# A change to a kernel

A Trainium2 kernel in Tile. Each change is traced through the code before it is run; then its result is given, and at the end why.

## The inputs

From the reference program:

~~~python
D_MODEL = 1024
BATCH = 1
SEQ = 2048
DEPTH = 1
ATT_HEADS = 8
ATT_KV_HEADS = 2
ATT_HEAD_DIM = 128
ATT_GROUP = ATT_HEADS // ATT_KV_HEADS
ROPE_THETA = 500000.0
ROPE_FRACTION = 4
IDX_HEADS = 4
IDX_DIM = 64
TOPK_MAX = 256
Q_BLOCK = 128
SSM_EXPAND = 2
SSM_D_INNER = SSM_EXPAND * D_MODEL
SSM_HEAD_DIM = 64
SSM_HEADS = SSM_D_INNER // SSM_HEAD_DIM
SSM_GROUPS = 4
SSM_STATE = 128
SSM_CONV = 4
SSM_CHUNK = 128
N_BRANCHES = 2
EPS = 1e-6
ATT_Q_DIM = ATT_HEADS * ATT_HEAD_DIM
ATT_KV_DIM = ATT_KV_HEADS * ATT_HEAD_DIM
ATT_ROT_DIM = ATT_HEAD_DIM // ROPE_FRACTION
IDX_ROT_DIM = IDX_DIM // ROPE_FRACTION
SSM_CONV_DIM = SSM_D_INNER + 2 * SSM_GROUPS * SSM_STATE
IN_SPLITS = (ATT_Q_DIM, ATT_KV_DIM, ATT_KV_DIM, ATT_Q_DIM, IDX_HEADS * IDX_DIM, IDX_DIM, IDX_HEADS,
             SSM_D_INNER, SSM_CONV_DIM, SSM_HEADS, N_BRANCHES * D_MODEL)
IN_DIM = sum(IN_SPLITS)
kernel_name = "hybrid_dsa_mamba2_gated_block"
_drawn_inputs = setup_inputs
def setup_inputs(seed: int = 0) -> dict:
    key = jax.random.key(seed)
    ks = jax.random.split(key, 24)
    nrm = jax.random.normal
    f32 = jnp.float32
    dt0 = jnp.exp(jax.random.uniform(ks[14], (DEPTH, SSM_HEADS), dtype=f32)
                  * (np.log(0.1) - np.log(0.001)) + np.log(0.001))
    return {
        "x": nrm(ks[0], (BATCH, SEQ, D_MODEL), f32),
        "c": nrm(ks[1], (BATCH, D_MODEL), f32),
        "positions": jnp.broadcast_to(jnp.arange(SEQ, dtype=jnp.int32)[None, :], (BATCH, SEQ)),
        "ada_w": nrm(ks[2], (DEPTH, D_MODEL, 3 * D_MODEL), f32) * (0.5 * D_MODEL ** -0.5),
        "ada_b": nrm(ks[3], (DEPTH, 3 * D_MODEL), f32) * 0.01,
        "norm_g": 1.0 + 0.1 * nrm(ks[4], (DEPTH, D_MODEL), f32),
        "w_in": nrm(ks[5], (DEPTH, D_MODEL, IN_DIM), f32) * D_MODEL ** -0.5,
        "q_norm_g": 1.0 + 0.1 * nrm(ks[6], (DEPTH, ATT_HEAD_DIM), f32),
        "k_norm_g": 1.0 + 0.1 * nrm(ks[7], (DEPTH, ATT_HEAD_DIM), f32),
        "idx_k_ln_g": 1.0 + 0.1 * nrm(ks[8], (DEPTH, IDX_DIM), f32),
        "idx_k_ln_b": 0.01 * nrm(ks[9], (DEPTH, IDX_DIM), f32),
        "conv_w": nrm(ks[10], (DEPTH, SSM_CONV, SSM_CONV_DIM), f32) * SSM_CONV ** -0.5,
        "conv_b": 0.01 * nrm(ks[11], (DEPTH, SSM_CONV_DIM), f32),
        "dt_bias": dt0 + jnp.log(-jnp.expm1(-dt0)),
        "a_log": jnp.log(jax.random.uniform(ks[12], (DEPTH, SSM_HEADS), f32, 1.0, 16.0)),
        "d_skip": 1.0 + 0.1 * nrm(ks[13], (DEPTH, SSM_HEADS), f32),
        "ssm_norm_g": 1.0 + 0.1 * nrm(ks[15], (DEPTH, SSM_D_INNER), f32),
        "w_branch_att": nrm(ks[16], (DEPTH, ATT_Q_DIM, D_MODEL), f32) * ATT_Q_DIM ** -0.5,
        "w_branch_ssm": nrm(ks[17], (DEPTH, SSM_D_INNER, D_MODEL), f32) * SSM_D_INNER ** -0.5,
        "w_out": nrm(ks[18], (DEPTH, D_MODEL, D_MODEL), f32) * D_MODEL ** -0.5,
    }
def setup_inputs(seed=0):
    import zlib
    import numpy as np
    out = dict(_drawn_inputs(seed))
    spreads = {}
    factors = {'ada_b': 8.0,
     'q_norm_g': 8.0,
     'k_norm_g': 8.0,
     'idx_k_ln_g': 8.0,
     'idx_k_ln_b': 42.59,
     'conv_b': 8.0,
     'd_skip': 5.792,
     'ssm_norm_g': 3.251}
    for name, (base, spread) in spreads.items():
        noise = np.random.default_rng([zlib.crc32(name.encode()), seed]).standard_normal(out[name].shape)
        drawn = base * np.exp(spread * noise) if base else spread * noise
        out[name] = jnp.asarray(drawn.astype(out[name].dtype))
    for name, factor in factors.items():
        out[name] = (out[name] * factor).astype(out[name].dtype)
    return out
~~~

## The kernel

This version passes the check below. Parts that the changes do not touch are left out, as marked.

~~~python
import math
from contextlib import ExitStack
import numpy as _np
import concourse.bass as bass
import concourse.tile as tile
from concourse import mybir
import concourse._compat as _compat
def _warn_once_fixed(msg, *args, **kwargs):
    pass
_compat.warn_once_per_call_stack = _warn_once_fixed
_compat.log.warn_once_per_call_stack = _warn_once_fixed
try:
    bass.log.warn_once_per_call_stack = _warn_once_fixed
except Exception:
    pass
F32 = mybir.dt.float32
F32R = mybir.dt.float32r
BF16 = mybir.dt.bfloat16
I32 = mybir.dt.int32
U8 = mybir.dt.uint8
I8 = mybir.dt.int8
AF = mybir.ActivationFunctionType
OP = mybir.AluOpType
AX = mybir.AxisListType
PSUM = bass.MemoryType.PSUM
DRAM = bass.MemoryType.DRAM
P = 128
D = 1024
KC = D // P
HD = 128
NH = 8
ROPE_HALF = 16
IH = 4
ID = 64
IDX_HALF = 8
SH = 32
SG = 4
SP = 64
EPS = 1e-6
THETA = 500000.0
BIG = 1e30
LOWEST = -3.0e38
C_Q, C_K, C_V, C_ZA = 0, 1024, 1280, 1536
C_QI, C_DT, C_G = 2560, 8004, 8036
C_ZS, C_X, C_B, C_C = 2884, 4932, 6980, 7492
def inv_freq(rot):
    return _np.power(_np.float32(THETA), -(_np.arange(0, rot, 2, dtype=_np.float32) / _np.float32(rot))).astype(_np.float32)
RATE_B = 0.4
BG_PS = dict(tr=2, bg=4)
MM_PS = dict(mm=2)
SC_T = "bg"
Q_T = "tr"
RB_T = "tr"
OUT_T = ("bg", "bg")
ATT_PS = dict(ao=1, tx=1)
TURNS = ["tr", "tr", "tx"]
RA = 1.1
ORDER = lambda n: list(range(n))
LAG = 0
ADA = 7
PK = (4.0, 4.0)
PQ = (3.8, 3.8)
PX = (2.8, 2.8)
PZ = (4.0, 4.0)
PA = (4.0, 4.0)
PG = (4.0, 3.6)
PT = 1.0
SCY = 8.0
RSX = "gpsimd"
RSI = "vector"
RSK = "vector"
RSQ = "vector"
RSS = ("vector", "vector")
PB = 0
ASB = (7, 7)
YR = ("vector", "gpsimd")
ECB = ("vector", "gpsimd")
XTB = 2
TB = (2, 2, 3)
SSDC = (3.5, 2, 2)
OUTN = (1, 1, 1, 1)
YT = 1
SEB = 2
SYB = 5
RBD = 2
ZR = "gpsimd"
XB = 2
WE = "vector"
HD_V = (8, 8)
HD_P = (0, 0)
TURN = 2
WB = 8
RAW = 3
class Layer:
    def __init__(self, ctx, tc, a, out):
        self.ctx, self.tc, self.nc, self.a, self.out = ctx, tc, tc.nc, a, out
        self.S = a["x"].shape[1]
        self.HT = self.S // 2
        self.NT = self.S // P
        self.topk = min(256, self.S // 4)
        self.dram = ctx.enter_context(tc.tile_pool(name="scratch", bufs=1, space=DRAM))
        self.const = ctx.enter_context(tc.tile_pool(name="const", bufs=1))
        self.bg, self.credit, self.done, self.ps = [], 0.0, set(), {}
        self.later = 0
    def pump(self, us):
        self.credit = min(self.credit + us * self.scale, 40.0)
        main = self.tc.cur_priority
        self.tc.cur_priority = max(self.later, main + LAG)
        while self.credit > 0 and self.bg:
            try:
                r = next(self.bg[0])
                if r == 0:
                    break
                self.credit -= r
            except StopIteration:
                self.bg.pop(0)
        self.later = self.tc.cur_priority
        self.tc.cur_priority = main
    def drain(self, key=None):
        while self.bg and (key is None or key not in self.done):
            try:
                if next(self.bg[0]) == 0:
                    raise RuntimeError("background work waits for what never comes")
            except StopIteration:
                self.bg.pop(0)
    def banks(self, ctx, name, side="left", **bufs):
        pool = ctx.enter_context(self.tc.tile_pool(name=name, bufs=1, space=PSUM, side=side))
        for tag, n in bufs.items():
            self.ps[tag] = (pool, n)
    def bank(self, tag):
        pool, n = self.ps[tag]
        return pool.tile([P, 512], F32, name=tag, tag=tag, bufs=n)
    def mm3(self, ps, sh, sl, mh, ml, start, stop):
        t = self.nc.tensor
        t.matmul(ps, sh, mh, start=start, stop=False)
        t.matmul(ps, sl, mh, start=False, stop=False)
        t.matmul(ps, sh, ml, start=False, stop=stop)
    def rsqrt(self, pool, v, n, eng, eps=EPS, scale=1.0):
        nc = self.nc
        w = pool.tile([P, n], F32, name="rs_w", tag="rs_w", bufs=2)
        i = pool.tile([P, n], I32, name="rs_i", tag="rs_i", bufs=2)
        y = pool.tile([P, n], F32, name="rs_y", tag="rs_y", bufs=3)
        s = pool.tile([P, n], F32, name="rs_s", tag="rs_s", bufs=2)
        e = getattr(nc, eng)
        e.tensor_scalar(w, v, scale, eps, op0=OP.mult, op1=OP.add)
# ... lines 146 to 157 left out
    def consts(self):
        nc, a, c = self.nc, self.a, self.const
        self.ident = c.tile([P, P], F32, name="ident")
        nc.gpsimd.memset(self.ident, 0.0)
        nc.gpsimd.affine_select(self.ident, self.ident, pattern=[[-1, P]], compare_op=OP.not_equal,
                                fill=1.0, base=0, channel_multiplier=1)
        with self.tc.tile_pool(name="cvec", bufs=1) as cp:
            v = cp.tile([KC, P], F32, name="cv")
            nc.scalar.dma_start(v, a["c"].rearrange("b (k p) -> (b k) p", p=P))
            pt = self.bank("mm")
            nc.tensor.transpose(pt[:, 0:KC], v, self.ident[0:KC, 0:KC])
            self.sc = c.tile([P, KC], F32, name="sc")
            nc.scalar.activation(self.sc, pt[:, 0:KC], AF.Silu)
        self.ones = c.tile([P, P], F32, name="ones")
        nc.gpsimd.memset(self.ones, 1.0)
        self.tri = c.tile([P, P], F32, name="tri")
        nc.gpsimd.memset(self.tri, 1.0)
        nc.gpsimd.affine_select(self.tri, self.tri, pattern=[[1, P]], compare_op=OP.is_ge,
                                fill=0.0, base=0, channel_multiplier=-1)
        self.keep = c.tile([P, P], F32, name="keep")
        nc.gpsimd.memset(self.keep, 3.3e38)
        nc.gpsimd.affine_select(self.keep, self.keep, pattern=[[-1, P]], compare_op=OP.is_ge,
                                fill=LOWEST, base=0, channel_multiplier=1)
        self.cm = c.tile([P, 2 * P], BF16, name="cm")
        nc.gpsimd.memset(self.cm, 0.0)
        nc.gpsimd.affine_select(self.cm[:, P:], self.cm[:, P:], pattern=[[-1, P]], compare_op=OP.is_ge,
                                fill=-BIG, base=0, channel_multiplier=1)
    def small_vectors(self):
        nc, a, c = self.nc, self.a, self.const
        tmp = ExitStack()
        cp = tmp.enter_context(self.tc.tile_pool(name="cols", bufs=1))
        va = cp.tile([P, P], F32, name="va")
        vb = cp.tile([P, P], F32, name="vb")
# ... lines 191 to 201 left out
        self.ca = c.tile([P, P], F32, name="ca")
        self.cb = c.tile([P, P], F32, name="cb")
# ... lines 204 to 206 left out
        def bcast(name, ap, n):
            t = c.tile([P, n], F32, name=name)
            nc.scalar.dma_start(t, ap.to_broadcast([P, n]))
            return t
# ... lines 211 to 217 left out
    def rope_tables(self):
        nc, c, NT = self.nc, self.const, self.NT
        nf = ROPE_HALF + IDX_HALF
        room = self.hpool.tile([P, KC * 512], F32R, name="h_hi", tag="h_hi", bufs=self.HT // 512)
        at = [0]
        def part(n, dt=F32):
            at[0] += n
            return room.bitcast(dt)[:, at[0] - n:at[0]]
        def table(dt=F32):
            return part(NT * nf, dt).rearrange("p (t f) -> p t f", t=NT)
# ... lines 228 to 243 left out
        self.cos = c.tile([P, NT, nf], F32, name="cos")
        self.sin = c.tile([P, NT, nf], F32, name="sin")
# ... lines 246 to 261 left out
    def mod_cols(self, pool, part, bufs, bank):
        nc = self.nc
        acc = pool.tile([P, D], F32, name="adacc", tag="adacc", bufs=1 + (bufs > 4))
        ps = self.bank(bank)
        for k in range(KC):
            w = pool.tile([P, D], F32, name="adaw", tag=f"adaw{k == KC - 1}", bufs=bufs if k < KC - 1 else 1 + (bufs > 4))
# ... lines 268 to 272 left out
        for v, col, o in ((acc, self.ones[:, 0:1], 0), (w, self.sc[:, KC - 1:KC], KC)):
# ... lines 274 to 276 left out
    def modulation(self, pool, x):
        nc, c = self.nc, self.const
        self.shift = c.tile([P, KC], F32, name="shift")
        self.amp = c.tile([P, KC], F32, name="amp")
# ... lines 281 to 285 left out
        b1 = pool.tile([P, KC], F32, name="b1")
# ... lines 287 to 291 left out
    def mod_gate(self, pool):
        nc, p = self.nc, pool
        p1, p2 = self.mod_cols(pool, 2, 3, "bg")
        g = p.tile([P, P], F32, name="gcol")
        nc.vector.memset(g, 0.0)
        nc.vector.tensor_tensor(g[:, 0:KC], p1, self.gb, op=OP.add)
        nc.vector.tensor_tensor(g[:, 0:KC], p2, g[:, 0:KC], op=OP.add)
        pt = self.bank("tr")
        nc.tensor.transpose(pt[:, 0:P], g, self.ident)
        nc.vector.tensor_copy(g[0:KC], pt[0:KC, 0:P])
        nc.sync.dma_start(self.gate_d.rearrange("b (k p) -> (b k) p", p=P), g[0:KC])
    def x_pair(self, row, on_act=False):
        nc, p = self.nc, self.xpool
        x = p.tile([P, 2, D], F32, name="x", bufs=2)
        nc.sync.dma_start(x, self.a["x"][0, row:row + 2 * P, :].rearrange("(t p) d -> p t d", p=P))
        ss = p.tile([P, 2], F32, name="ss", bufs=2)
        for t in range(2):
            junk = p.tile([P, 512], F32, name="h", bufs=3)
# ... lines 310 to 317 left out
    def h_steps(self, h, x, half, tags, keep):
# ... lines 319 to 321 left out
        for k in range(0, KC, 2):
# ... lines 323 to 327 left out
            e = p.tile([P, 512], F32, name="h", bufs=3).rearrange("p (j l) -> p j l", j=2)
# ... lines 329 to 336 left out
    def h_new(self):
        sbs = self.HT // 512
        return tuple(self.hpool.tile([P, KC, 512], F32R, name=n, tag=n, bufs=sbs) for n in ("h_hi", "h_lo"))
    def h_gen(self, s, row, tags, keep=None, on_act=False):
        x = [self.x_pair(row, on_act)]
        yield
        x.append(self.x_pair(row + 256))
        h = self.h_new()
        for half in range(2):
            yield from self.h_steps(h, x[half], half, tags, keep)
        self.h[s] = h
    def h_again(self, s, src):
        nc = self.nc
        hi, lo = h = self.h_new()
        raw = lo.bitcast(F32)
        for k in range(0, KC, 2):
            nc.sync.dma_start(raw[:, k:k + 2], src[:, k:k + 2])
        yield
        for k in range(KC):
            nc.scalar.copy(hi[:, k], raw[:, k])
            nc.vector.tensor_tensor(lo[:, k], raw[:, k], hi[:, k].bitcast(F32), op=OP.subtract)
            yield
        self.h[s] = h
    def split_w(self, raw, cols=512, pool=None):
        nc, p = self.nc, pool or self.wpool
        hi = p.tile([P, 512], F32R, name="w_hi", tag="w_hi", bufs=self.wb)
        lo = p.tile([P, 512], F32R, name="w_lo", tag="w_lo", bufs=self.wb)
        nc.scalar.copy(hi[:, :cols], raw[:, :cols])
        self.w_eng.tensor_tensor(lo[:, :cols], raw[:, :cols], hi[:, :cols].bitcast(F32), op=OP.subtract)
        return hi, lo
    def w_tok(self, segs, pool=None):
        cols = sum(n for _, n in segs)
        res = []
        for k in range(KC):
            raw = self.wpool.tile([P, 512], F32, name="w_raw", tag="w_raw", bufs=RAW)
            o = 0
            for c0, n in segs:
                self.nc.sync.dma_start(raw[:, o:o + n], self.a["w_in"][0, k * P:(k + 1) * P, c0:c0 + n])
                o += n
            hi, lo = self.split_w(raw, cols, pool)
            res.append((hi[:, :cols], lo[:, :cols]))
        return res
    def w_strip(self, c0):
        res = []
        w = self.a["w_in"][0].rearrange("(k p) c -> p k c", p=P)
        for j in range(2):
            raw = self.wpool.tile([P, 512], F32, name="w_raw", tag="w_raw", bufs=RAW)
            self.nc.sync.dma_start(raw.rearrange("p (k c) -> p k c", k=4), w[:, 4 * j:4 * j + 4, c0:c0 + P])
            hi, lo = self.split_w(raw)
            for k in range(4):
                res.append((hi[:, k * P:(k + 1) * P], lo[:, k * P:(k + 1) * P]))
        return res
    def proj_tok(self, w, t):
        cols = w[0][0].shape[1]
        ps = self.bank("mm")
        hi, lo = self.h[t // 4]
        s = slice((t % 4) * P, (t % 4 + 1) * P)
        for k in range(KC):
            self.mm3(ps[:, :cols], hi[:, k, s], lo[:, k, s], w[k][0], w[k][1], k == 0, k == KC - 1)
        return ps
    def proj_strip(self, w, s):
        ps = self.bank("mm")
        hi, lo = self.h[s]
        for k in range(KC):
            self.mm3(ps, w[k][0], w[k][1], hi[:, k], lo[:, k], k == 0, k == KC - 1)
        return ps
    def rope(self, pool, x1, x2, t0, nt, half, heads):
# ... lines 404 to 408 left out
        t1, t2 = (pool.tile([P, nt * heads * half], F32, name=n, tag=n, bufs=1).rearrange(
# ... lines 410 to 416 left out
    def indexer_inputs(self, hf, w, g, beside):
        nc, p = self.nc, self.work
        nt = self.HT // P
        if hf not in self.dt:
            self.dt[hf] = self.const.tile([P, nt, SH], F32, name=f"dt{hf}")
        if True:
            t0 = hf * nt + 4 * g
            e = p.tile([P, 4, 324], F32, name="ie", bufs=1)
# ... lines 425 to 435 left out
            qd = self.dram.tile([4 * P, 256], F32, name=f"qi{hf}_{g}")
# ... lines 437 to 439 left out
            kd = p.tile([P, 4, 2, ID], F32, name="kd", bufs=1)
            k = kd[:, :, 0]
            mu = p.tile([P, 4], F32, name="mu", bufs=2)
            var = p.tile([P, 4], F32, name="var", bufs=2)
# ... lines 444 to 460 left out
            h = p.tile([P, 512], F32R, name="kih", bufs=1)
# ... lines 462 to 464 left out
    def pieces(self, n):
        res, o = [], 0
        while n - o > 0:
            m = min(512, n - o)
            if 0 < n - o - m < 256:
                m = n - o - 256 if n - o >= 512 else m
            res.append((o, m))
            o += m
        return res
    def index_scores(self, b, sc):
        nc, p = self.nc, self.spool
        n = (b + 1) * P
        q = p.tile([P, IH, 2, ID], F32, name="iq", bufs=1)
# ... lines 478 to 483 left out
        qh = p.tile([P, 512], F32R, name="iqh", bufs=1)
        ql = p.tile([P, 512], F32R, name="iql", bufs=1)
        nc.scalar.copy(qh, ps)
        nc.vector.tensor_tensor(ql, ps, qh.bitcast(F32), op=OP.subtract)
        for o, m in self.pieces(n):
            for h in range(IH):
# ... lines 490 to 493 left out
                r = p.tile([P, 512], F32, name="relu", bufs=2)
# ... lines 495 to 503 left out
    def scores_of(self, blocks, tag):
        buf = self.spool.tile([P, 2048], F32, name="score" + tag, bufs=1)
        sc, o = [], 0
        for b in blocks:
            sc.append(buf[:, o:o + (b + 1) * P])
            o += (b + 1) * P
            yield from self.index_scores(b, sc[-1])
        return sc
    def small(self, n, dt, name):
        return self.spool.tile([P, n], dt, name=name, bufs=2)
    def count(self, sc, thr, op, cnt):
        for i, x in enumerate(sc):
            n = x.shape[1]
            junk = self.spool.tile([P, 2048], U8, name="junk", bufs=1)
            t = thr if isinstance(thr, float) else thr[:, i:i + 1]
            self.nc.vector.tensor_scalar(junk[:, :n], x, t, 0.0, op0=op, op1=OP.add, accum_out=cnt[:, i:i + 1])
# ... lines 520 to 533 left out
    def search_sign(self, sc):
# ... lines 535 to 540 left out
        def signs(thr):
            for i, x in enumerate(sc):
                n = x.shape[1]
                junk = self.spool.tile([P, 2048], I8, name="sjunk", bufs=1)
                nc.scalar.activation(junk[:, :n], x, AF.Sign, scale=-1.0, bias=thr[:, i:i + 1],
                                     accum_out=sg[:, i:i + 1])
# ... lines 547 to 581 left out
    def choose(self, blocks, sc, T):
# ... lines 583 to 589 left out
        for i, b in enumerate(blocks):
            prev = None
            t1 = tf[:, i:i + 1]
            for o in range(0, (b + 1) * P, 512):
                m = min(512, (b + 1) * P - o)
                s = sc[i][:, o:o + m]
                eq = p.tile([P, 512], F32, name="eq", bufs=1)[:, :m]
                pre = p.tile([P, 512], F32, name="pre", bufs=2)[:, :m]
                self.done.add(f"mask{b}" if o + m == (b + 1) * P else None)
                sel = p.tile([P, 512], BF16, name="sel", bufs=2)[:, :m]
# ... lines 600 to 607 left out
    def select(self, bd, ba):
        sd = yield from self.scores_of(bd, "d")
        sa = yield from self.scores_of(ba, "a")
        runs = [self.search_exact(sd)]
        cost = sum(x.shape[1] for x in sd) * 1.05e-3 + 0.14 * len(sd) + 0.3
        if ba:
            runs.append(self.search_sign(sa))
            cost += 0.3
        T = [None, None]
        live = [0, 1][:len(runs)]
        while live:
            for r in list(live):
                try:
                    next(runs[r])
                except StopIteration as e:
                    T[r] = e.value
                    live.remove(r)
            yield cost
        yield from self.choose(bd, sd, T[0])
        if ba:
            yield from self.choose(ba, sa, T[1])
    def qk_norm(self, src, t0, nt, heads, g):
        nc, p = self.nc, self.work
        ss = p.tile([P, nt * heads], F32, name="qss", tag="qss", bufs=2)
        xh = src.rearrange("p t (h d) -> p t h d", d=HD)
        for t in range(nt):
            for h in range(heads):
                junk = p.tile([P, HD], BF16, name="qjunk", tag="qjunk", bufs=1)
# ... lines 636 to 642 left out
    def kv(self, hf, w, tiles, beside=iter(())):
        nc, p = self.nc, self.work
        nt = self.HT // P
        for t in tiles:
            t0 = hf * nt + t
            ke = p.tile([P, 2, 256], F32, name="ke", bufs=1)
            vh = p.tile([P, 2, 256], F32R, name="vh", bufs=1)
            vl = p.tile([P, 2, 256], F32R, name="vl", bufs=1)
# ... lines 651 to 660 left out
            for h in range(2):
# ... lines 662 to 664 left out
                kh = p.tile([P, 256], F32R, name="kh", bufs=1)
                kl = p.tile([P, 256], F32R, name="kl", bufs=1)
# ... lines 667 to 671 left out
    def queries(self, hf):
        nc, p = self.nc, self.work
        nt = self.HT // P
        for c in range(2):
            w = self.w_tok([(C_Q + 512 * c, 512)])
            for t in range(0, nt, 2):
                qe = p.tile([P, 2, 512], F32, name="qe", bufs=2)
# ... lines 679 to 685 left out
    def z_ssm(self, hf):
        nc, p = self.nc, self.work
        nt = self.HT // P
        for c in range(4):
            w = self.w_tok([(C_ZS + 512 * c, 512)])
            for t in range(nt):
                ps = self.proj_tok(w, t)
                e = p.tile([P, 512], F32, name="ev", tag="ev", bufs=2)
                nc.scalar.activation(e, ps, AF.Silu)
                nc.scalar.dma_start(self.zs[hf][t * P:(t + 1) * P, c * 512:(c + 1) * 512], e)
                self.pump(PZ[hf])
    def strip_jobs(self, hf, kind):
        if kind == "xbc":
            return [(C_X + j * P, self.xbc_unit, (hf, j)) for j in range(24)]
        if kind == "z":
            return [(C_ZA + j * P, self.plain_unit, (j, AF.Silu, self.za[hf], PA[hf])) for j in range(8)]
        return [(C_G + j * P, self.plain_unit, (j, AF.Copy, self.gt[hf], PG[hf])) for j in range(16)]
    def strips(self, jobs):
        for c0, unit, args in jobs:
            w = self.w_strip(c0)
            for s in range(self.HT // 512):
                unit(self.proj_strip(w, s), s, *args)
    def strip_block(self, jobs, ws, s, beside=iter(())):
        for (_, unit, args), w in zip(jobs, ws):
            unit(self.proj_strip(w, s), s, *args)
            for _ in range(-(-10 // len(jobs))):
                next(beside, None)
        for _ in beside:
            pass
    def plain_unit(self, ps, s, j, func, dst, us):
        nc, p = self.nc, self.work
        e = p.tile([P, 512], F32, name="ev", tag="ev", bufs=2)
        nc.scalar.activation(e, ps, func)
        nc.scalar.dma_start(dst[j * P:(j + 1) * P, s * 512:(s + 1) * 512], e)
        self.pump(us)
    def xbc_unit(self, ps, s, hf, j):
        nc, p = self.nc, self.work
        sbs = self.HT // 512
        xr = p.tile([P, 515], F32, name="xr", bufs=2)
# ... lines 725 to 732 left out
        y = p.tile([P, 512], F32, name="cv", bufs=2)
# ... lines 734 to 742 left out
        if j < 20:
# ... lines 744 to 746 left out
            e = p.tile([P, 512], F32, name="ev", tag="ev", bufs=2)
# ... lines 748 to 752 left out
    def ssd_scalars(self, hf):
# ... lines 754 to 756 left out
        with self.tc.tile_pool(name=f"dts{hf}", bufs=1, side="right") as p:
            x = self.dt[hf].rearrange("p t h -> p (t h)")
            u = p.tile([P, m], F32, name="u")
            z = p.tile([P, m], F32, name="z")
            z2 = p.tile([P, m], F32, name="z2")
# ... lines 762 to 776 left out
            adt = p.tile([P, nt, SH], F32, name="adt")
            nc.vector.tensor_tensor(adt, self.dt[hf], self.neg_a[:, None, :].to_broadcast([P, nt, SH]), op=OP.mult)
            adt = adt.rearrange("p t h -> p (t h)")
            ps = self.bank("bg")
            nc.tensor.matmul(ps[:, :m], self.tri, adt, start=True, stop=True)
            sv = (p if hf else c).tile([P, 4, m], F32, name="sv", tag="sv", bufs=1)
            acf, ea, cd, ddf = (sv[:, i] for i in range(4))
            nc.vector.tensor_copy(acf, ps[:, :m])
            ps = self.bank("bg")
            nc.tensor.matmul(ps[:, :m], self.ones, adt, start=True, stop=True)
            nc.scalar.activation(ea, acf, AF.Exp)
            nc.scalar.activation(cd, ps[:, :m], AF.Exp)
            nc.vector.tensor_tensor(ddf, ps[:, :m], acf, op=OP.subtract)
            nc.vector.tensor_scalar(ddf, ddf, 0.0, None, op0=OP.min)
            nc.scalar.activation(ddf, ddf, AF.Exp)
            if hf:
                nc.sync.dma_start(self.sv_d, sv)
            else:
                self.sv[0] = sv
            for o in range(0, m, P):
                pt = self.bank("tr")
                nc.tensor.transpose(pt[:, :P], acf[:, o:o + P], self.ident)
                e = p.tile([P, P], F32, name="ae", bufs=2)
                nc.vector.tensor_copy(e, pt[:, :P])
                nc.sync.dma_start(self.acT[hf][o:o + P], e)
    def ssd_chunk(self, hf, c):
        first = hf == 0 and c == 0
        last = hf == 1 and c == self.HT // P - 1
        ss = self.ssd_pool.tile([P, SG], F32, name="sss", bufs=2)
        ys = []
        for g in range(SG):
            u = self.ssd_group(hf, c, g, first, last, ss[:, g:g + 1])
            next(u)
            yield SSDC[0]
            yield from self.ssd_rest()
            self.live = (u, hf, c, ss, ys)
    def ssd_rest(self):
        if self.live:
            u, hf, c, ss, ys = self.live
            self.live = None
            next(u)
            yield SSDC[1]
            ys.append(next(u))
            yield SSDC[2]
            if self.outs:
                self.ssd_out(*self.outs.pop(0))
            if len(ys) == SG:
                r = self.rsqrt(self.ssd_pool, ss, SG, RSS[self.attending], scale=1.0 / 512)
                self.outs += [(hf, c, g, ys[g], r[:, g:g + 1]) for g in range(SG)]
                yield 0.6
    def ssd_flush(self):
        yield from self.ssd_rest()
        while self.outs:
            self.ssd_out(*self.outs.pop(0))
            yield 0.6
    def ssd_group(self, hf, c, g, first, last, ss):
        nc, p = self.nc, self.ssd_pool
        ac, ea, cd, ds = (self.sv[hf][:, i].rearrange("p (t h) -> p t h", h=SH) for i in range(4))
        idle = nc.gpsimd if self.attending else nc.vector
        tk = slice(c * P, (c + 1) * P)
        hs = slice(8 * g, 8 * g + 8)
        gs = slice(g * P, (g + 1) * P)
        b3 = [P, 8, SP]
        def spread(v):
            return v[:, :, None].to_broadcast(b3)
        def heads(v):
            return v.rearrange("p (h d) -> p h d", h=8)
        e = p.tile([P, 8, P], F32, name="se", bufs=SEB)
        r0 = c * SH + 8 * g
        nc.sync.dma_start(e, self.acT[hf][r0:r0 + 8].rearrange("h l -> (h l)")[None, :].to_broadcast([P, 8 * P]).rearrange(
            "p (h l) -> p h l", h=8))
        bT, cT, bt = (p.tile([P, P], F32, name=n, bufs=2) for n in ("bT", "cT", "bt"))
        nc.sync.dma_start(bT, self.bT[hf][gs, tk])
        nc.sync.dma_start(cT, self.cT[hf][gs, tk])
        nc.sync.dma_start(bt, self.bt[hf][tk, gs])
        x = p.tile([P, 512], F32, name="sx", bufs=XB)
        z = p.tile([P, 512], F32, name="sz", bufs=2)
        nc.sync.dma_start(x, self.xs[hf][tk, g * 512:(g + 1) * 512])
        nc.sync.dma_start(z, self.zs[hf][tk, g * 512:(g + 1) * 512])
        ch, cl, bh, bl = (p.tile([P, P], F32R, name=n, bufs=2) for n in ("ch", "cl", "bh", "bl"))
        for s, h, l in ((cT, ch, cl), (bt, bh, bl)):
            nc.scalar.copy(h, s)
            nc.gpsimd.tensor_tensor(l, s, h.bitcast(F32), op=OP.subtract)
        dv = HD_V[self.attending]
        k = dv + HD_P[self.attending]
        for h in range(8):
            col = ac[:, c, 8 * g + h:8 * g + h + 1]
            if h < k:
                (nc.vector if h < dv else nc.gpsimd).tensor_scalar(e[:, h], e[:, h], col, 0.0, op0=OP.subtract, op1=OP.min)
            else:
                nc.scalar.activation(e[:, h], e[:, h], AF.Relu, bias=col, scale=-1.0)
        if k:
            nc.scalar.activation(e[:, :k], e[:, :k], AF.Exp)
        if k < 8:
            nc.scalar.activation(e[:, k:], e[:, k:], AF.Exp, scale=-1.0)
        ps = self.bank("bg")
        nc.tensor.matmul(ps[:, :P], bT, cT, start=True, stop=True)
        cbm = p.tile([P, P], F32, name="cbm", bufs=2)
        nc.vector.tensor_tensor(cbm, ps[:, :P], self.tri, op=OP.mult)
        getattr(nc, ECB[self.attending]).tensor_tensor(e, e, cbm[:, None, :].to_broadcast([P, 8, P]), op=OP.mult)
        xt = p.tile([P, 512], F32, name="sxt", bufs=XTB)
        nc.gpsimd.tensor_tensor(heads(xt), heads(x), spread(self.dt[hf][:, c, hs]), op=OP.mult)
        nc.gpsimd.tensor_tensor(heads(x), heads(x), spread(self.dsk[:, hs]), op=OP.mult)
        yield
        st = self.state[:, g]
        y = p.tile([P, 512], F32, name="sy", bufs=SYB)
        if not first:
            sh = p.tile([P, 512], F32R, name="sth", tag="shi", bufs=2)
            sl = p.tile([P, 512], F32R, name="stl", tag="slo", bufs=2)
            nc.scalar.copy(sh, st)
            nc.gpsimd.tensor_tensor(sl, st, sh.bitcast(F32), op=OP.subtract)
            yo = self.bank("bg")
            self.mm3(yo, ch, cl, sh, sl, True, True)
            nc.vector.tensor_tensor(heads(y), heads(yo), spread(ea[:, c, hs]), op=OP.mult)
        yd = self.bank("bg")
        for h in range(8):
# ... lines 893 to 897 left out
        if not last:
            xw = p.tile([P, 512], F32, name="sxw", bufs=1)
            xh = p.tile([P, 512], F32R, name="sxh", tag="shi", bufs=2)
            xl = p.tile([P, 512], F32R, name="sxl", tag="slo", bufs=2)
# ... lines 902 to 911 left out
        idle.tensor_tensor(y, y, z, op=OP.mult)
        nc.scalar.activation(z, y, AF.Square, accum_out=ss)
        yield y
    def ssd_out(self, hf, c, g, y, r):
        nc, p = self.nc, self.ssd_pool
        tk = slice(c * P, (c + 1) * P)
        getattr(nc, YR[self.attending]).tensor_scalar(y, y, r, None, op0=OP.mult)
        pt = self.bank(OUT_T[self.attending])
        for k in range(4):
            nc.tensor.transpose(pt[:, k * P:(k + 1) * P], y[:, k * P:(k + 1) * P], self.ident)
        yt = p.tile([P, 512], F32, name="yt", bufs=YT)
        nc.scalar.copy(yt, pt)
        nc.scalar.dma_start(self.yT[hf][g * 512:(g + 1) * 512, tk].rearrange("(k c) l -> c k l", c=P),
                            yt.rearrange("p (k l) -> p k l", k=4))
    def load_kv(self, kv, g, hf):
        nc, HT, nt = self.nc, self.HT, self.HT // P
        p = self.apool
        for n, src in (("kT_hi", self.k_hi), ("kT_lo", self.k_lo)):
            t = p.tile([P, HT], F32R, name=f"{n}{hf}")
            nc.sync.dma_start(t.bitcast(F32), src[hf][g])
            kv[n, hf] = t
        for n, src in (("vt_hi", self.v_hi), ("vt_lo", self.v_lo)):
            t = p.tile([P, nt, HD], F32R, name=f"{n}{hf}")
            nc.sync.dma_start(t.bitcast(F32), src[hf][:, g * HD:(g + 1) * HD].rearrange("(t p) c -> p t c", p=P))
            kv[n, hf] = t
    def key_pieces(self, n):
        HT = self.HT
        res = [(0, o, o, m) for o, m in self.pieces(min(n, HT))]
        if n > HT:
            res += [(1, o, HT + o, m) for o, m in self.pieces(n - HT)]
        return res
    def att_prep(self, g, b, kv):
        nc, p = self.nc, self.apool
        nt = self.HT // P
        hf, t = divmod(b, nt)
        n = (b + 1) * P
        tk = slice(t * P, (t + 1) * P)
        q = p.tile([P, 512], F32, name="aq", bufs=2)
# ... lines 950 to 952 left out
        else:
            mask = p.tile([P, self.S], BF16, name="am", bufs=2)[:, :n]
# ... lines 955 to 958 left out
        qh = p.tile([P, 512], F32R, name="qh", bufs=2)
        ql = p.tile([P, 512], F32R, name="ql", bufs=2)
        nc.scalar.copy(qh, pt)
        nc.vector.tensor_tensor(ql, pt, qh.bitcast(F32), op=OP.subtract)
        z = p.tile([P, 512], F32, name="az", bufs=2)
        nc.sync.dma_start(z.rearrange("p (h l) -> p h l", h=4),
                          self.za[hf][g * 512:(g + 1) * 512, tk].rearrange("(h d) l -> d h l", d=HD))
        sums = p.tile([P, 8], F32, name="asum", bufs=2)
        return dict(g=g, b=b, kv=kv, hf=hf, n=n, tk=tk, mask=mask, qh=qh, ql=ql, z=z, sums=sums, pr=[])
    def att_scores(self, u):
        nc, p = self.nc, self.apool
        n, kv = u["n"], u["kv"]
        HT = self.HT
        pcs = self.key_pieces(n)
        parts = [(0, min(n, HT))] + ([(HT, n - HT)] if n > HT else [])
        for i in range(4):
            s = [p.tile([P, HT], F32, name=f"as{t}", tag=f"as{t}", bufs=ASB[t])[:, :m]
                 for t, (_, m) in zip((0, 1) if len(parts) > 1 else (u["b"] % 2,), parts)]
            mx = p.tile([P, 8], F32, name="amx", bufs=2)
# ... lines 978 to 986 left out
            nm = p.tile([P, 1], F32, name="anm", bufs=2)
# ... lines 988 to 994 left out
    def att_values(self, u):
# ... lines 996 to 1006 left out
        else:
            row = self.dram.tile([4, P], F32, name=f"rs{g}_{b}")
            nc.sync.dma_start(row.rearrange("h q -> q h"), sums)
            rb = p.tile([P, 4, P], F32, name="ar", bufs=1)
# ... lines 1011 to 1013 left out
        def turned(j):
            pt = self.bank(self.turns[j % len(self.turns)])
            for i in range(4):
                nc.tensor.transpose(pt[:, i * P:(i + 1) * P], u["pr"][i][j // nt][:, j % nt * P:(j % nt + 1) * P], self.ident)
            ph = p.tile([P, 512], F32R, name="ph", bufs=3)
            pl = p.tile([P, 512], F32R, name="pl", bufs=3)
            nc.scalar.copy(ph, pt)
            nc.vector.tensor_tensor(pl, pt, ph.bitcast(F32), op=OP.subtract)
            return ph, pl
        ahead = turned(0)
# ... lines 1024 to 1037 left out
        def start(k):
            g, b = todo[k]
            if b in self.mask:
                self.drain(f"mask{b}")
            u = self.att_prep(g, b, kv[g])
            for hf in range(2):
                if ("kT_hi", hf) not in kv[g] and b >= hf * nt - (2 if g == 0 else 0):
                    self.load_kv(kv[g], g, hf)
            return u, self.att_scores(u), 4 * len(self.key_pieces(u["n"]))
# ... lines 1047 to 1066 left out
    def prep_w(self, pool, tag, bufs, src, g=None):
        nc, p = self.nc, pool
        raw = p.tile([P, 512], F32, name="bw", tag="bw", bufs=2)
        nc.sync.dma_start(raw, src)
        hi = p.tile([P, 512], F32R, name=tag + "h", tag=tag + "h", bufs=bufs)
        lo = p.tile([P, 512], F32R, name=tag + "l", tag=tag + "l", bufs=bufs)
# ... lines 1073 to 1079 left out
    def w_early(self, mh, k):
        return self.prep_w(self.wa, "wa", 8, self.a["w_branch_att"][0, k * P:(k + 1) * P, mh * 512:(mh + 1) * 512])
    def w_late(self, mh, k):
        src = self.a["w_branch_ssm"][0, k * P:(k + 1) * P, mh * 512:(mh + 1) * 512]
        return self.prep_w(self.wbp, "wb", 20, src, self.ca[:, 48 + k:49 + k])
    def w_last(self, c, k):
        src = self.a["w_out"][0, k * P:(k + 1) * P, c * 512:(c + 1) * 512]
        return self.prep_w(*((self.wa, "wa", 8) if c == 0 else (self.wbp, "wb", 20)), src)
    def split_m(self, src, shape=None):
        nc, p = self.nc, self.tb
        raw = p.tile([P, 512], F32, name="bm", bufs=TB[0])
        nc.sync.dma_start(raw if shape is None else raw.rearrange("p (k l) -> p k l", k=shape), src)
        hi = p.tile([P, 512], F32R, name="bmh", bufs=TB[1])
        lo = p.tile([P, 512], F32R, name="bml", bufs=TB[2])
        nc.scalar.copy(hi, raw)
        nc.vector.tensor_tensor(lo, raw, hi.bitcast(F32), op=OP.subtract)
        return hi, lo
    def branches(self):
# ... lines 1098 to 1102 left out
        for mh in range(2):
            for s in range(sbs):
# ... lines 1105 to 1108 left out
                for br, (nk, ws) in enumerate(((8, early), (16, late))):
# ... lines 1110 to 1117 left out
                    for i in range(4):
                        m0 = br * D + mh * 512 + i * P
                        g = p.tile([P, 512], F32, name="bg", bufs=4)
                        nc.sync.dma_start(g, self.gt[hf][m0:m0 + P, tk])
                        nc.scalar.activation(g, g, AF.Sigmoid)
                        if br == 0:
                            mg[i] = p.tile([P, 512], F32, name=f"mg{i}", bufs=1)
                            nc.vector.tensor_tensor(mg[i], acc[i], g, op=OP.mult)
                        else:
                            nc.vector.tensor_tensor(g, acc[i], g, op=OP.mult)
                            o = p.tile([P, 512], F32, name="mo", bufs=2)
# ... lines 1129 to 1134 left out
    def output(self):
        nc, p = self.nc, self.tp
        gate = p.tile([P, D], F32, name="gate")
        nc.sync.dma_start(gate, self.gate_d.to_broadcast([P, D]))
        for t in range(self.NT):
# ... lines 1140 to 1143 left out
            for c in range(2):
                cs = slice(c * 512, (c + 1) * 512)
                x = p.tile([P, 512], F32, name="bg", bufs=4)
                nc.sync.dma_start(x, self.a["x"][0, t * P:(t + 1) * P, cs])
                y = p.tile([P, 512], F32, name="mo", bufs=2)
# ... lines 1149 to 1157 left out
    def wait(self, *keys):
        while not all(k in self.done for k in keys):
            yield 0
    def phase_bg(self):
        tc = self.tc
        yield from self.wait("idx")
        with tc.tile_pool(name="ada2", bufs=1, side="right") as p:
            self.mod_gate(p)
        yield 10.0
        for hf in range(2):
            self.ssd_scalars(hf)
            yield SCY
        groups = self.batches(list(self.mask))
        rounds = [(groups[i], groups[i + 1] if i + 1 < len(groups) else []) for i in range(0, len(groups), 2)]
        chunks = [(hf, c) for hf in range(2) for c in range(self.HT // P)]
        def ssd_now():
            return chunks and f"ssm{chunks[0][0]}" in self.done and (self.prefer == "ssd" or not rounds)
        while rounds or chunks:
            if ssd_now():
                hf = chunks[0][0]
                if hf not in self.sv:
                    self.sv[hf] = self.const.tile([P, 4, self.HT // P * SH], F32, name="sv", tag="sv", bufs=1)
                    self.nc.sync.dma_start(self.sv[hf], self.sv_d)
                with tc.tile_pool(name=f"ssd{hf}_{chunks[0][1]}", bufs=1, side="right") as self.ssd_pool:
                    while ssd_now() and chunks[0][0] == hf:
                        yield from self.ssd_chunk(*chunks.pop(0))
                    yield from self.ssd_flush()
            elif rounds:
                with tc.tile_pool(name=f"search{len(rounds)}", bufs=1, side="right") as self.spool:
                    while rounds and not ssd_now():
                        yield from self.select(*rounds.pop(0))
            else:
                yield 0
        yield from self.wait("att")
        self.wa = self.outer.enter_context(tc.tile_pool(name="wa", bufs=1, side="right"))
        self.tb = self.outer.enter_context(tc.tile_pool(name="tb", bufs=1, side="right"))
# ... lines 1194 to 1197 left out
    def batches(self, blocks):
        left, res = sorted(blocks, reverse=True), []
        while left:
            g, room = [], 16
            for b in list(left):
                if b + 1 <= room:
                    g.append(b)
                    room -= b + 1
                    left.remove(b)
            res.append(g)
        return res
    def run(self):
# ... lines 1210 to 1212 left out
        self.qi, self.dt, self.sv, self.outs, self.live = {}, {}, {}, [], None
# ... lines 1214 to 1223 left out
        self.bT = [d([512, HT], F32, name=f"bT{i}") for i in h2]
        self.cT = [d([512, HT], F32, name=f"cT{i}") for i in h2]
        self.bt = [d([HT, 512], F32, name=f"bt{i}") for i in h2]
        self.sv_d = d([P, 4, nt * SH], F32, name="sv_d")
        self.acT = [d([nt * SH, P], F32, name=f"acT{i}") for i in h2]
        self.oT = [d([D, HT], F32, name=f"oT{i}") for i in h2]
        self.yT = [d([2 * D, HT], F32, name=f"yT{i}") for i in h2]
        self.mT = [d([D, 512], F32, name=f"mT{i}") for i in range(S // 512)]
        self.mask = {b: d([P, (b + 1) * P], BF16, name=f"mask{b}") for b in range(self.NT) if (b + 1) * P > self.topk}
        self.turn = TURN
        self.scale = 1.0
        self.attending = 0
        banks = ExitStack()
        self.banks(banks, "ps_bg", side="right", **BG_PS)
        self.outer = self.ctx
        kkp = self.ctx.enter_context(tc.tile_pool(name="kkp", bufs=1, side="right"))
        with ExitStack() as st:
# ... lines 1241 to 1243 left out
            self.wix = self.const.tile([P, self.NT, IH], F32, name="wix")
            self.halo = self.const.tile([P, 24, 3], F32, name="halo")
            self.state = self.const.tile([P, SG, 512], F32, name="state")
            self.gb = self.const.tile([P, KC], F32, name="gb")
            self.gate_d = self.dram.tile([1, D], F32, name="gate_d")
            self.h = [None] * (HT // 512)
            self.hpool = st.enter_context(tc.tile_pool(name="hpool", bufs=1))
            self.wpool = st.enter_context(tc.tile_pool(name="wpool", bufs=1))
            self.wb = WB
            self.w_eng = nc.gpsimd
            self.bg.append(self.phase_bg())
            self.kk = kkp.tile([P, S], F32R, name="kk")
            sbs = HT // 512
            blocks = [(hf, s) for hf in (1, 0) for s in range(sbs)]
            self.hs = [self.dram.tile([P, KC, 512], F32, name=f"hs{i}") for i in range(sbs)]
            with tc.tile_pool(name="xn", bufs=1) as self.xpool:
                gens = [self.h_gen(s, hf * HT + s * 512, ("tr", "bg"), self.hs[s] if hf else None, (hf, s) == blocks[0])
                        for hf, s in blocks]
                with tc.tile_pool(name="ada", bufs=1, side="right") as ada:
# ... lines 1263 to 1268 left out
                with tc.tile_pool(name="idx", bufs=1) as self.work:
# ... lines 1270 to 1278 left out
            def queries(hf):
                with tc.tile_pool(name=f"qkv{hf}", bufs=1) as self.work:
                    self.queries(hf)
            self.prefer = "search"
            with tc.tile_pool(name="strips0", bufs=1) as strips:
# ... lines 1284 to 1312 left out
            with tc.tile_pool(name="strips1", bufs=1) as self.work:
                self.strips(self.strip_jobs(1, "gate"))
        with ExitStack() as st:
            self.banks(st, "ps_att", **ATT_PS)
            self.turns = TURNS
            self.apool = st.enter_context(tc.tile_pool(name="att", bufs=1))
# ... lines 1319 to 1323 left out
        self.wbp = self.ctx.enter_context(tc.tile_pool(name="wb", bufs=1))
        self.tp = self.ctx.enter_context(tc.tile_pool(name="tail", bufs=1))
        self.branches()
        self.output()
_INS = ['x', 'c', 'positions', 'ada_w', 'ada_b', 'norm_g', 'w_in', 'q_norm_g', 'k_norm_g', 'idx_k_ln_g', 'idx_k_ln_b',
        'conv_w', 'conv_b', 'dt_bias', 'a_log', 'd_skip', 'ssm_norm_g', 'w_branch_att', 'w_branch_ssm', 'w_out']
TC = dict(schedule_with_timeline_sim=True)
def build(nc, tc, aps, out):
    with ExitStack() as ctx:
        Layer(ctx, tc, aps, out).run()
def kernel(**inputs):
# ... lines 1335 to 1338 left out
    for name in _INS:
        v = _np.ascontiguousarray(inputs[name])
        arrays[f"in_{name}_dram"] = v
        aps[name] = nc.dram_tensor(f"in_{name}_dram", v.shape, mybir.dt.from_np(v.dtype), kind="ExternalInput").ap()
    shape = inputs["x"].shape
    out = nc.dram_tensor("out_0_dram", shape, F32, kind="ExternalOutput").ap()
# ... lines 1345 to 1349 left out
~~~

## The check

Each version is built for the chip and then run in the instruction-level simulator with its race detector on. The run must end, and the outputs must be finite and agree with the reference within bounds. A version can fail by a data race, a semaphore race, a deadlock, NaN or inf, wrong values, a read of memory that it has not written, or a refusal by the build. The simulator fills memory that was never written with NaN and refuses most reads of bytes that still belong to an earlier tile. Tile gives a tile its slot at its first write; tiles of one tag take their slots in the order in which the code first writes them, while other ready work may be reordered; a deadlock over slots is found when the kernel is built.

## Change 1, to the kernel above

~~~diff
--- before.py
+++ after.py
@@ -74,20 +74,18 @@
 PB = 0
 ASB = (7, 7)
 YR = ("vector", "gpsimd")
-ECB = ("vector", "gpsimd")
 XTB = 2
 TB = (2, 2, 3)
-SSDC = (3.5, 2, 2)
+SSDC = (3.0, 2, 2)
 OUTN = (1, 1, 1, 1)
 YT = 1
-SEB = 2
+SEB = 3
 SYB = 5
 RBD = 2
 ZR = "gpsimd"
-XB = 2
+XB = 3
+ZB = 3
 WE = "vector"
-HD_V = (8, 8)
-HD_P = (0, 0)
 TURN = 2
 WB = 8
 RAW = 3
@@ -102,6 +100,7 @@
         self.const = ctx.enter_context(tc.tile_pool(name="const", bufs=1))
         self.bg, self.credit, self.done, self.ps = [], 0.0, set(), {}
         self.later = 0
+        self.ahead = None
     def pump(self, us):
         self.credit = min(self.credit + us * self.scale, 40.0)
         main = self.tc.cur_priority
@@ -789,6 +788,7 @@
             nc.vector.tensor_tensor(ddf, ps[:, :m], acf, op=OP.subtract)
             nc.vector.tensor_scalar(ddf, ddf, 0.0, None, op0=OP.min)
             nc.scalar.activation(ddf, ddf, AF.Exp)
+            nc.vector.tensor_scalar(acf, acf, -1.0, None, op0=OP.mult)
             if hf:
                 nc.sync.dma_start(self.sv_d, sv)
             else:
@@ -799,13 +799,19 @@
                 e = p.tile([P, P], F32, name="ae", bufs=2)
                 nc.vector.tensor_copy(e, pt[:, :P])
                 nc.sync.dma_start(self.acT[hf][o:o + P], e)
-    def ssd_chunk(self, hf, c):
+    def ssd_chunk(self, hf, c, more):
         first = hf == 0 and c == 0
         last = hf == 1 and c == self.HT // P - 1
         ss = self.ssd_pool.tile([P, SG], F32, name="sss", bufs=2)
         ys = []
         for g in range(SG):
-            u = self.ssd_group(hf, c, g, first, last, ss[:, g:g + 1])
+            v = self.ahead or self.ssd_load(hf, c, g)
+            self.ahead = None
+            if g + 1 < SG:
+                self.ahead = self.ssd_load(hf, c, g + 1)
+            elif more():
+                self.ahead = self.ssd_load(hf, c + 1, 0)
+            u = self.ssd_group(hf, c, g, first, last, ss[:, g:g + 1], v)
             next(u)
             yield SSDC[0]
             yield from self.ssd_rest()
@@ -829,18 +835,10 @@
         while self.outs:
             self.ssd_out(*self.outs.pop(0))
             yield 0.6
-    def ssd_group(self, hf, c, g, first, last, ss):
+    def ssd_load(self, hf, c, g):
         nc, p = self.nc, self.ssd_pool
-        ac, ea, cd, ds = (self.sv[hf][:, i].rearrange("p (t h) -> p t h", h=SH) for i in range(4))
-        idle = nc.gpsimd if self.attending else nc.vector
         tk = slice(c * P, (c + 1) * P)
-        hs = slice(8 * g, 8 * g + 8)
         gs = slice(g * P, (g + 1) * P)
-        b3 = [P, 8, SP]
-        def spread(v):
-            return v[:, :, None].to_broadcast(b3)
-        def heads(v):
-            return v.rearrange("p (h d) -> p h d", h=8)
         e = p.tile([P, 8, P], F32, name="se", bufs=SEB)
         r0 = c * SH + 8 * g
         nc.sync.dma_start(e, self.acT[hf][r0:r0 + 8].rearrange("h l -> (h l)")[None, :].to_broadcast([P, 8 * P]).rearrange(
@@ -850,30 +848,33 @@
         nc.sync.dma_start(cT, self.cT[hf][gs, tk])
         nc.sync.dma_start(bt, self.bt[hf][tk, gs])
         x = p.tile([P, 512], F32, name="sx", bufs=XB)
-        z = p.tile([P, 512], F32, name="sz", bufs=2)
+        z = p.tile([P, 512], F32, name="sz", bufs=ZB)
         nc.sync.dma_start(x, self.xs[hf][tk, g * 512:(g + 1) * 512])
         nc.sync.dma_start(z, self.zs[hf][tk, g * 512:(g + 1) * 512])
+        return e, bT, cT, bt, x, z
+    def ssd_group(self, hf, c, g, first, last, ss, v):
+        nc, p = self.nc, self.ssd_pool
+        nac, ea, cd, ds = (self.sv[hf][:, i].rearrange("p (t h) -> p t h", h=SH) for i in range(4))
+        idle = nc.gpsimd if self.attending else nc.vector
+        hs = slice(8 * g, 8 * g + 8)
+        b3 = [P, 8, SP]
+        def spread(v):
+            return v[:, :, None].to_broadcast(b3)
+        def heads(v):
+            return v.rearrange("p (h d) -> p h d", h=8)
+        e, bT, cT, bt, x, z = v
         ch, cl, bh, bl = (p.tile([P, P], F32R, name=n, bufs=2) for n in ("ch", "cl", "bh", "bl"))
         for s, h, l in ((cT, ch, cl), (bt, bh, bl)):
             nc.scalar.copy(h, s)
             nc.gpsimd.tensor_tensor(l, s, h.bitcast(F32), op=OP.subtract)
-        dv = HD_V[self.attending]
-        k = dv + HD_P[self.attending]
+        nc.vector.tensor_tensor(e, e, nac[:, c, hs][:, :, None].to_broadcast([P, 8, P]), op=OP.max)
         for h in range(8):
-            col = ac[:, c, 8 * g + h:8 * g + h + 1]
-            if h < k:
-                (nc.vector if h < dv else nc.gpsimd).tensor_scalar(e[:, h], e[:, h], col, 0.0, op0=OP.subtract, op1=OP.min)
-            else:
-                nc.scalar.activation(e[:, h], e[:, h], AF.Relu, bias=col, scale=-1.0)
-        if k:
-            nc.scalar.activation(e[:, :k], e[:, :k], AF.Exp)
-        if k < 8:
-            nc.scalar.activation(e[:, k:], e[:, k:], AF.Exp, scale=-1.0)
+            nc.scalar.activation(e[:, h], e[:, h], AF.Exp, bias=nac[:, c, 8 * g + h:8 * g + h + 1], scale=-1.0)
         ps = self.bank("bg")
         nc.tensor.matmul(ps[:, :P], bT, cT, start=True, stop=True)
         cbm = p.tile([P, P], F32, name="cbm", bufs=2)
         nc.vector.tensor_tensor(cbm, ps[:, :P], self.tri, op=OP.mult)
-        getattr(nc, ECB[self.attending]).tensor_tensor(e, e, cbm[:, None, :].to_broadcast([P, 8, P]), op=OP.mult)
+        nc.vector.tensor_tensor(e, e, cbm[:, None, :].to_broadcast([P, 8, P]), op=OP.mult)
         xt = p.tile([P, 512], F32, name="sxt", bufs=XTB)
         nc.gpsimd.tensor_tensor(heads(xt), heads(x), spread(self.dt[hf][:, c, hs]), op=OP.mult)
         nc.gpsimd.tensor_tensor(heads(x), heads(x), spread(self.dsk[:, hs]), op=OP.mult)
@@ -1179,13 +1180,16 @@
                     self.sv[hf] = self.const.tile([P, 4, self.HT // P * SH], F32, name="sv", tag="sv", bufs=1)
                     self.nc.sync.dma_start(self.sv[hf], self.sv_d)
                 with tc.tile_pool(name=f"ssd{hf}_{chunks[0][1]}", bufs=1, side="right") as self.ssd_pool:
-                    while ssd_now() and chunks[0][0] == hf:
-                        yield from self.ssd_chunk(*chunks.pop(0))
+                    while self.ahead or (ssd_now() and chunks[0][0] == hf):
+                        hf, c = chunks.pop(0)
+                        yield from self.ssd_chunk(hf, c, lambda: ssd_now() and chunks[0][0] == hf)
                     yield from self.ssd_flush()
             elif rounds:
                 with tc.tile_pool(name=f"search{len(rounds)}", bufs=1, side="right") as self.spool:
                     while rounds and not ssd_now():
                         yield from self.select(*rounds.pop(0))
+                if not rounds:
+                    self.kk_room.close()
             else:
                 yield 0
         yield from self.wait("att")
@@ -1236,7 +1240,8 @@
         banks = ExitStack()
         self.banks(banks, "ps_bg", side="right", **BG_PS)
         self.outer = self.ctx
-        kkp = self.ctx.enter_context(tc.tile_pool(name="kkp", bufs=1, side="right"))
+        self.kk_room = ExitStack()
+        kkp = self.kk_room.enter_context(tc.tile_pool(name="kkp", bufs=1, side="right"))
         with ExitStack() as st:
             self.banks(st, "ps_mm", **MM_PS)
             self.consts()
~~~

### Trace

1. The hunks, in order.
- Constants: `ECB`, `HD_V`, `HD_P` removed; `SSDC[0]` 3.5 to 3.0; `SEB` 2 to 3 (tag `se`); `XB` 2 to 3 (tag `sx`); new `ZB = 3` (tag `sz`).
- `__init__`: new `self.ahead = None`.
- `ssd_scalars`: `acf` (`sv[:, 0]`) negated in place before the DMA to `sv_d` and the transposes into `acT`.
- `ssd_chunk`: takes `more`; calls `ssd_load` one group ahead.
- `ssd_group` split: `ssd_load` holds the DMAs into `se`, `bT`, `cT`, `bt`, `sx`, `sz`.
- `ssd_group`: `ac` renamed `nac`; the decay becomes one VectorE `max` and eight `Exp` with bias; the `cbm` multiply fixed on VectorE.
- `phase_bg`: loop continues while `self.ahead`; `self.kk_room.close()` after the last search round.
- `run`: pool `kkp` moves from `self.ctx` to `self.kk_room`.

2. Removed names. The printed uses of `ECB`, `HD_V`, `HD_P` all go in the same diff. `tk` and `gs` leave `ssd_group`; no printed line there uses them, nor `ac`. Lines 893 to 897 and 902 to 911 are left out.

3. The negation. Readers of `acf` before it: `activation(ea, acf, AF.Exp)` and `tensor_tensor(ddf, ps[:, :m], acf, op=OP.subtract)`. Both are traced earlier on the tile `sv`, so they see the positive-sign cumulative sum a; Tile draws the write-after-read edge to the ScalarE reader. Readers after it: `dma_start(self.sv_d, sv)` for `hf` 1, `self.sv[0] = sv` for `hf` 0, and `transpose(pt[:, :P], acf[:, o:o + P], ...)`. Thus `nac` and `acT` both hold n = -a, in both halves, while `ea`, `cd`, `ds` keep their values.

4. The decay values. `e[p, h, l]` is loaded from `acT` row `c * SH + 8 * g + h`, broadcast over partitions: n_l. The column `nac[:, c, 8 * g + h]` is n_p. Old: exp(min(a_l - a_p, 0)). New: e = max(n_l, n_p), then `Exp` with `scale=-1.0`, `bias` n_p. The Trainium skill, "ScalarE: Activation LUTs", gives func(scale·in + bias), hence exp(n_p - max(n_l, n_p)) = exp(min(n_p - n_l, 0)) = exp(min(a_l - a_p, 0)). With a_l = -5, a_p = -2: max(5, 2) = 5, exp(2 - 5) = exp(-3), as before. With a_l = -2, a_p = -5: max is 5, exp(0) = 1, later zeroed by `self.tri` in `cbm`. The argument is never positive, so no inf; the single fused rounding equals the old subtraction.

5. Operands. `tensor_tensor(e, e, nac[:, c, hs][:, :, None].to_broadcast([P, 8, P]), op=OP.max)`: fp32 SBUF, [128, 8, 128], both inputs from partition 0, one quadrant. The bias is a [128, 1] fp32 SBUF slice, a per-partition pointer operand. The `max`, the eight `Exp` and the `cbm` multiply all touch the tile `e`, and Tile chains them. No PSUM use changes.

6. Slots, with L for `ssd_load`, A for the first part of `ssd_group`, B and C for its later parts. Trace order in a fresh pool: L0, L1, A0, (no live group), L2, A1, B0, C0, L3, A2, B1, C1, L(c+1,0), A3, B2, C2, then L(c+1,1), A(c+1,0), B3, C3.
- `se`: written in Lk, alive into part B at least. At L2 the live tiles are 0, 1, 2: three, `SEB = 3`. L3 needs tile 0's slot; B0 and C0 are traced before it.
- `sz`: last used in C, `activation(z, y, AF.Square, accum_out=ss)`. L3 comes after C0; three slots suffice with `ZB = 3`.
- `sx`: a span no longer than that of `sz`, `XB = 3`.
- `bT`, `cT`, `bt` at `bufs=2`: printed readers are `scalar.copy(h, s)`, the GpSimd subtract and `matmul(ps[:, :P], bT, cT, ...)`, all in A. L2 takes tile 0's slot after A0, L3 takes tile 1's after A1.
- `ch`, `cl`, `bh`, `bl`, `sxt`, `cbm` are still created in A, so their spans are unchanged.
Every reuse waits only on instructions traced earlier, so no cycle over slots forms.

7. Does a load one group early read DRAM not yet written? Within a chunk L(g+1) reads the same half's `bT`, `cT`, `bt`, `xs`, `zs`. Across chunks `more()` demands `ssd_now() and chunks[0][0] == hf`, and `ssd_now()` demands `f"ssm{hf}" in self.done`, the gate every chunk already passes. `acT[hf]` is written in `ssd_scalars`, traced before the loop. The writers precede the reads in the trace.

8. Indices and edges. HT = 1024, nt = 8. Chunks are listed in order and the current one is popped first, so `chunks[0]` is (hf, c+1) when `more()` holds. At (0, 7), `chunks[0][0]` is 1, `more()` is false and `acT[0]` row 256 is never addressed; highest rows are 7·32 + 24 = 248 to 255. At (1, 7), `chunks` is empty and `more()` is falsy. Can prefetched tiles outlive their pool? If `self.prefer` changes after a prefetch, `while self.ahead or ...` runs one more chunk, which consumes them; its own `more()` is then false. `self.ahead` is None whenever the `with` ends. `self.ahead or self.ssd_load(...)` tests a non-empty tuple, which is true.

9. Closing `kkp`. `rounds`: masks exist for b = 2..15; `batches` gives [15], [14], [13], [12,2], [11,3], [10,4], [9,5], [8,6], [7], so five rounds. The close follows the exit of the search pool with `rounds` empty, so the `elif rounds` arm is not entered again and the close runs once. Nesting on the right side: `kkp`, then `ada`, `ada2`, `dts0`, `dts1`, then the `ssd`/`search` pools. `ada` encloses lines before `idx`; the others are `with` blocks of `phase_bg`, already left. `wa` and `tb` open later, after `wait("att")`. `kkp` is therefore the innermost right SBUF pool among those printed. `ps_bg` is PSUM. Who reads `self.kk` afterwards? No printed line does; the loop of `index_scores` is left out, and `index_scores` is reached only through `select`, which has ended. Left pools are open at the close; they are on the other side.

10. Space. Growth of the ssd pool per partition: `se` 8·128·4 = 4096 B, `sx` 2048 B, `sz` 2048 B, 8192 B in all. `kk` is 2048·4 = 8192 B, freed exactly. An ssd pool opened after the close leaves the total unchanged. One opened while rounds remain, under `self.prefer == "ssd"`, sits on `kkp` and costs 8 KiB more than before. The printed setting is `self.prefer = "search"`; any later setting lies in lines left out, and the full total cannot be formed. With the printed setting `ssd_now()` needs `not rounds`, which puts every ssd pool after the close.

11. Weighing. No printed line gives a certain fault. The arithmetic matches, three slots cover three live tiles, and the prefetch stays inside its pool. Possible faults, ranked: a refusal for SBUF space if an ssd pool opens before `kkp` closes (step 10); a refusal over pool order; wrong values from an unprinted reader of `sv[:, 0]`. The riskiest new access is the cross-chunk `ssd_load(hf, c + 1, 0)`, closed by `while self.ahead or (...)` and the test in `more`. The version is expected to pass.

Verdict before the run: it passes the check (chance of passing: 77 in 100).

### Result

The version passed the check. It also gave the right result on a Trainium2 chip.

## Why change 1 passed

A near version produced NaN or inf:

~~~text
NonfiniteError: dt.float32@se_10662_set+896:[[1024, 128], [1, 128]]_acted has 2747 nonfinite elements, 16.766357421875%
~~~

From that version to this one:

~~~diff
--- before.py
+++ after.py
@@ -77,5 +77,5 @@
 XTB = 2
 TB = (2, 2, 3)
-SSDC = (1.8, 2, 2)
+SSDC = (3.0, 2, 2)
 OUTN = (1, 1, 1, 1)
 YT = 1
@@ -789,4 +789,9 @@
             nc.vector.tensor_scalar(ddf, ddf, 0.0, None, op0=OP.min)
             nc.scalar.activation(ddf, ddf, AF.Exp)
+            nc.vector.tensor_scalar(acf, acf, -1.0, None, op0=OP.mult)
+            if hf:
+                nc.sync.dma_start(self.sv_d, sv)
+            else:
+                self.sv[0] = sv
             for o in range(0, m, P):
                 pt = self.bank("tr")
@@ -795,9 +800,4 @@
                 nc.vector.tensor_copy(e, pt[:, :P])
                 nc.sync.dma_start(self.acT[hf][o:o + P], e)
-            nc.vector.tensor_scalar(acf, acf, -1.0, None, op0=OP.mult)
-            if hf:
-                nc.sync.dma_start(self.sv_d, sv)
-            else:
-                self.sv[0] = sv
     def ssd_chunk(self, hf, c, more):
         first = hf == 0 and c == 0
@@ -868,11 +868,12 @@
             nc.scalar.copy(h, s)
             nc.gpsimd.tensor_tensor(l, s, h.bitcast(F32), op=OP.subtract)
+        nc.vector.tensor_tensor(e, e, nac[:, c, hs][:, :, None].to_broadcast([P, 8, P]), op=OP.max)
         for h in range(8):
-            nc.scalar.activation(e[:, h], e[:, h], AF.Exp, bias=nac[:, c, 8 * g + h:8 * g + h + 1])
+            nc.scalar.activation(e[:, h], e[:, h], AF.Exp, bias=nac[:, c, 8 * g + h:8 * g + h + 1], scale=-1.0)
         ps = self.bank("bg")
         nc.tensor.matmul(ps[:, :P], bT, cT, start=True, stop=True)
         cbm = p.tile([P, P], F32, name="cbm", bufs=2)
         nc.vector.tensor_tensor(cbm, ps[:, :P], self.tri, op=OP.mult)
-        nc.vector.scalar_tensor_tensor(e, e, 1.0, cbm[:, None, :].to_broadcast([P, 8, P]), op0=OP.min, op1=OP.mult)
+        nc.vector.tensor_tensor(e, e, cbm[:, None, :].to_broadcast([P, 8, P]), op=OP.mult)
         xt = p.tile([P, 512], F32, name="sxt", bufs=XTB)
         nc.gpsimd.tensor_tensor(heads(xt), heads(x), spread(self.dt[hf][:, c, hs]), op=OP.mult)
~~~

The change could most easily have broken in the rewritten decay of `ssd_group`, where the clamp must act before `Exp`. In the near version `acT` still held the un-negated `acf`, and `Exp` ran on a_l − a_p with no clamp; the `min` with 1.0 came only afterwards, in `scalar_tensor_tensor`. `acf` sums `self.dt[hf] * self.neg_a`, so on the side that `self.tri` later masks the argument is positive and `Exp` overflows. The message names an `se` tile, offset 896 = 7·128 (head 7), one [128, 128] slice, 2747 of 16384 elements, 16.77%. It does not name the instruction; `_acted` points likely to that `Exp`.

Two lines keep this version right. `tensor_scalar(acf, acf, -1.0, None, op0=OP.mult)` now precedes the transposes, so `acT` and `nac` both hold n = −a. `tensor_tensor(e, e, nac[:, c, hs]..., op=OP.max)` precedes `Exp` with `scale=-1.0`. The rule is from the Trainium skill, "ScalarE: Activation LUTs": out = func(scale·in + bias). The argument n_p − max(n_l, n_p) is never positive. Before the change, `op0=OP.subtract, op1=OP.min` with 0.0 gave the same protection ahead of `Exp`.

The later `min` would turn +inf into 1.0, so the near version's final values may have been right; no chip run of it is shown.

The trace in hindsight. Step 4 decided it: "The argument is never positive, so no inf"; its decay values rest on step 3's order of the negation. The pass settles the three doubts of step 11: the build found SBUF room, accepted `self.kk_room.close()`, and no unprinted reader of `sv[:, 0]` was harmed. Steps 2, 6 (the last readers of `se` and `sx`), 9 (readers of `self.kk`) and 10 (later settings of `self.prefer`) rested on left-out lines. Step 11 named the cross-chunk load as the riskiest access; the near version's run shows the fragile place was the clamp before `Exp`.

To carry over. When a clamp and a subtraction are folded into an activation's `scale` and `bias`, work out the sign of both operands at each write and check that the clamp still acts before `Exp`, also on elements that a mask zeroes later.
